# A change to a kernel

A Trainium2 kernel in raw Bass. Each change is traced through the code before it is run; then its result is given, and at the end why.

## The inputs

From the reference program:

~~~python
D_MODEL = 2048
BATCH = 1
SEQ = 512
DEPTH = 1
MEM_LEN = 256
HEAD_DIM = 128
N_CONV_GROUPS = 4
CONV_W = N_CONV_GROUPS * HEAD_DIM
CONV_K = 31
N_FOX_HEADS = 8
FOX_W = N_FOX_HEADS * HEAD_DIM
N_MEM_HEADS = 4
MEM_W = N_MEM_HEADS * HEAD_DIM
MIX_W = CONV_W + FOX_W + MEM_W
Q_BLOCK = 128
EPS = 1e-6
FORGET_BIAS_INIT = 2.0
SPLITS = (
    CONV_W,
    2 * CONV_W,
    3 * CONV_W,
    3 * CONV_W + FOX_W,
    3 * CONV_W + 2 * FOX_W,
    3 * CONV_W + 3 * FOX_W,
    3 * CONV_W + 3 * FOX_W + N_FOX_HEADS,
    3 * CONV_W + 4 * FOX_W + N_FOX_HEADS,
    3 * CONV_W + 4 * FOX_W + N_FOX_HEADS + MEM_W,
)
D_IN = 3 * CONV_W + 4 * FOX_W + N_FOX_HEADS + 2 * MEM_W
CHUNK = 64
MIX_WIDTH = D_MODEL
ATT_WIDTH = MIX_WIDTH // 2
HG_WIDTH = MIX_WIDTH - ATT_WIDTH
ATT_HEAD_DIM = 128
ATT_HEADS = ATT_WIDTH // ATT_HEAD_DIM
ATT_LEFT_CHUNKS = 8
ATT_BAND = ATT_LEFT_CHUNKS + 1
MAX_REL = 128
HG_EXPAND = 128
HG_HEADS = HG_WIDTH // HG_EXPAND
HG_KDIM = HG_EXPAND
def setup_inputs(seed=0):
    out = dict(first_inputs(seed))
    for name, value in second_inputs(seed + 1).items():
        if name != "x":
            out[name + "_2"] = value
    return out
def setup_inputs(seed=0):
    import zlib
    import numpy as np
    out = dict(_drawn_inputs(seed))
    spreads = {}
    factors = {'norm_g': 2.717,
     'mem_norm_g': 8.0,
     'b_f': 52.144,
     'conv_b': 7.751,
     'conv_ln_g': 5.496,
     'conv_ln_b': 8.0,
     'b_ada_2': 5.746,
     'q_norm_g_2': 8.0,
     'k_norm_g_2': 8.0,
     'rel_bias_2': 2.972,
     'lower_bounds_2': 2.842}
    for name, (base, spread) in spreads.items():
        noise = np.random.default_rng([zlib.crc32(name.encode()), seed]).standard_normal(out[name].shape)
        drawn = base * np.exp(spread * noise) if base else spread * noise
        out[name] = __import__('jax').numpy.asarray(drawn.astype(out[name].dtype))
    for name, factor in factors.items():
        out[name] = (out[name] * factor).astype(out[name].dtype)
    return out
~~~

## The kernel

This version passes the check below. Parts that the changes do not touch are left out, as marked.

~~~python
from contextlib import ExitStack
import concourse.bass as bass
from concourse import mybir
ALU = mybir.AluOpType
ACT = mybir.ActivationFunctionType
AX_X = mybir.AxisListType.X
F32 = mybir.dt.float32
F32R = mybir.dt.float32r
BF16 = mybir.dt.bfloat16
U16 = mybir.dt.uint16
P = 128
D = 2048
KT = D // P
S = 512
# ... lines 15 to 27 left out
NATT = 8
# ... lines 29 to 57 left out
TILE0 = {}
_t = 0
for _name, (_n, _w) in PHASES.items():
    TILE0[_name] = _t
# ... lines 62 to 75 left out
        self.sem, self.base, self.per = sem, {}, {}
# ... lines 77 to 84 left out
        self.eng, self.sem, self.n = eng, sem, 0
    def step(self, ins):
        self.n += 1
        ins.then_inc(self.sem, 1)
    def settle(self):
        if self.n:
            self.eng.wait_ge(self.sem, self.n)
# ... lines 92 to 97 left out
def build(nc, wt, ada, bias, xT, memT, pw, cols_d, consts_d, starts_d, masks_d, spill, c_row, cum_rows, out):
    ctx = ExitStack()
    with ctx:
        def sb(name, shape, dt=F32, stack=ctx):
            return stack.enter_context(nc.sbuf_tensor(name, shape, dt))
        def sem(name):
            return ctx.enter_context(nc.semaphore(name))
        act_hi = sb("act_hi", [P, KT, S], F32R)
        act_lo = sb("act_lo", [P, KT, S], F32R)
# ... lines 107 to 109 left out
        Y = sb("Y", [P, KT, S])
        raw = sb("raw", [P, 2, D])
        w_hi = sb("w_hi", [P, 2, D], F32R)
        w_lo = sb("w_lo", [P, 2, D], F32R)
# ... lines 114 to 118 left out
        mod = sb("mod", [P, 48])
# ... lines 120 to 122 left out
        gall = sb("gall", [P, KT])
# ... lines 124 to 127 left out
        ssq_a = sb("ssq_a", [P, S])
        ssq_b = sb("ssq_b", [P, S])
        r1 = sb("r1", [P, S])
        wk = sb("wk", [P, 4, S])
        ones_r = sb("ones_r", [P, P], F32R)
        ones, ident = consts[:, 0:P], consts[:, P:2 * P]
# ... lines 134 to 140 stand in the diff
        hP = mkv[:, 0, 0, :].rearrange("p (t n) -> p t n", t=2)
        hbk = mkv[:, 0, 2:4, :].rearrange("p a m -> p (a m)")
        with ExitStack() as early:
# ... lines 144 to 152 left out
        c_all = sb("c_all", [P, D], F32, first)
        cT = ssq_a
# ... lines 155 to 196 left out
        s_raw = [sem("s_raw0"), sem("s_raw1")]
# ... lines 198 to 202 left out
        w_hi_done = sem("w_hi_done")
        w_split = sem("w_split")
        proj_done = sem("proj_done")
        evac = [sem("evac0"), sem("evac1")]
        mem_split = sem("mem_split")
        moving = sem("moving")
        moving_hi = sem("moving_hi")
# ... lines 210 to 254 left out
        squares_ready = Count(sem("squares_ready"), out1=4)
        squares_added = Count(sem("squares_added"), out1=2)
        residual_tile = Count(sem("residual_tile"), out1=2)
# ... lines 258 to 273 left out
        scores_masked = Count(sem("scores_masked"), hg=1)
        kv_full = Count(sem("kv_full"), hg=2)
# ... lines 276 to 285 stand in the diff
                probsT_ready, value_ready, heads_full, heads_done, gate_in, gate_soft, gate_log, gate_sig,
                side_full, side_free, side_in, ln_ready, ln_soft, ln_log, ln_sig, pw_in, pw_full,
# ... lines 288 to 305 left out
        def tile_no(phase, i, j):
            return PHASES[phase][1] * i + (TILE0[phase] + j)
        def half(phase, i, j):
            return PHASES[phase][1] // 2 * i + (TILE0[phase] + j) // 2
        def slot(phase, j):
            return (TILE0[phase] + j) % 2
        def loop(eng, phase, body, peel=0, head=0, order=None):
            n = PHASES[phase][0]
            def once(i):
                if order is not None:
                    order.again()
                body(i)
                if order is not None:
                    order.settle()
            if order is not None:
                order.settle()
            for i in range(head):
                once(i)
            if n - peel - head > 1:
                with eng.Fori(head, n - peel) as i:
                    once(i)
            else:
                peel = n - head
            for i in range(n - peel, n):
                once(i)
        block = ctx.enter_context(nc.Block())
        @block.sync
        def _(sp):
            sp.dma_start(cols[:, :], cols_d).then_inc(s_cols, 16)
            for k in range(4):
                c = slice(k * S, (k + 1) * S)
                sp.dma_start(raw[:, 0, c], wt[0][:, c]).then_inc(s_first[k], 16)
                sp.dma_start(Y[:, k, :], xT[:, k, :]).then_inc(s_early[k], 16)
            sp.dma_start(raw[:, 1, :], wt[1]).then_inc(s_raw[1], 16)
            sp.dma_start(Y[:, 4:8, :], xT[:, 4:8, :]).then_inc(s_x[1], 16)
            sp.wait_ge(s_credits, 1)
            def load(phase, i, j, ahead=3):
# ... lines 343 to 345 left out
                sp.wait_ge(w_split, t + ahead)
                s = (TILE0[phase] + j + ahead) % 2
                sp.dma_start(raw[:, s, :], wt[t + ahead]).then_inc(s_raw[s], 16)
            load("quad", 0, 0, 2)
            for g in (2, 3):
                sp.dma_start(Y[:, 4 * g:4 * g + 4, :], xT[:, 4 * g:4 * g + 4, :]).then_inc(s_x[g], 16)
# ... lines 352 to 364 left out
            def ada_piece(g, slot):
# ... lines 366 to 369 left out
                sp.dma_start(ada_ring[:, slot, :], ada[g]).then_inc(s_ada[slot], 16)
# ... lines 371 to 387 left out
            def out1(i):
                for j in range(2):
                    load("out1", i, j)
                    ada_ahead("out1", i, j)
                    sp.wait_ge(residual_tile.sem, residual_tile.at("out1", i, j + 1))
                    sp.dma_start(spill[2 * i + j], Y[:, 2 * i + j, :]).then_inc(s_store[j], 16)
# ... lines 394 to 396 left out
            def att(i):
                sp.wait_ge(bias_used.sem, bias_used.at("att", i, 0))
                sp.dma_start(bt[:, :], bias[i]).then_inc(s_bias, 16)
# ... lines 400 to 404 left out
            loop(sp, "hg", lambda i: [load("hg", i, j) for j in range(4)])
# ... lines 406 to 410 left out
            def out2(i):
                for j in range(2):
# ... lines 413 to 415 left out
                    if not (isinstance(i, int) and i == 7):
                        sp.dma_start(stage2[:, j, :], spill[2 * i + (2 + j)]).then_inc(s_stage[j], 16)
            loop(sp, "out2", out2, peel=2)
            for j in range(2):
                sp.wait_ge(s_store[j], 16 * 16)
# ... lines 421 to 437 stand in the diff
                    mm(o, wh, lo[:, k, 0:n], start=False, stop=False)
                    last = mm(o, wl, hi[:, k, 0:n], start=False, stop=at == KT - 1)
                    if at == KT - 1:
                        last.then_inc(proj_done, 1)
                    elif used is not None:
                        last.then_inc(used, 1)
                    if hooks and at in hooks:
                        hooks[at]()
# ... lines 446 to 467 left out
            def quad():
                banks = (ps_s[:, 0, :], ps_s[:, 1, :], ps_t[:, 0, :], ps_t[:, 1, :])
                for k in range(KT):
# ... lines 471 to 473 left out
                    elif n == 0:
                        pe.wait_ge(w_split, TILE0["quad"] + g + 2)
                    pe.wait_ge(moving, 1 + k + 1)
                    if k == KT - 1:
                        side("xnorm", 0, 0, x_sum)
                    for m in range(4):
# ... lines 480 to 484 left out
                        if n == 3 and m == 3:
                            last.then_inc(proj_done, 1)
# ... lines 487 to 501 left out
            def scores(phase, i, t, q, k):
                pe.wait_ge(qk_ready.sem, qk_ready.at(phase, i, 1))
                pe.wait_ge(scores_free.sem, scores_free.at(phase, i, max(t - 1, 0)))
                w = P * (t + 1)
                mm(ps_s[:, t % 2, 0:w], q[:, t * P:(t + 1) * P], k[:, 0:w], start=True, stop=True,
                   skip_group_check=True).then_inc(scores_full.sem, 1)
# ... lines 508 to 578 left out
            project("gate", 0, 0, hooks={7: channel_sum(0)})
            project("gate", 0, 1, hooks={3: channel_sum(1)})
            project("gate", 0, 2)
            project("gate", 0, 3, used=x_used)
# ... lines 583 to 588 left out
                        last = mm(bank, pwt[:, c, m * P:(m + 1) * P], qkv[:, c, :], start=c == 0, stop=c == NCONV - 1)
                    last.then_inc(pw_full.sem, 1)
            late = [*range(4, KT), *range(4)]
# ... lines 592 to 599 stand in the diff
                mm(ps_x[:, :], ones, ssq_a[:, :], start=True, stop=False)
                pe.wait_ge(squares_ready.sem, squares_ready.at("out1", 7, 3))
                mm(ps_o[:, :], ones, wk[:, 3, :], start=False, stop=True).then_inc(norm2_sum, 1)
# ... lines 603 to 611 stand in the diff
                steps += [(j, k) for j in range(2) for k in range(LEAD, KT)]
# ... lines 613 to 619 stand in the diff
                    last = mm(ps_p[:, s, :], wl, act_hi[:, k, :], start=False, stop=k == KT - 1)
                    if k == KT - 1:
                        last.then_inc(proj_done, 1)
            def att(i):
                q, k, v = qkv2[:, 0, :], qkv2[:, 1, :], qkv2[:, 2, :]
                def square_sum(j):
# ... lines 626 to 632 stand in the diff
                    sums, scored = {4: lambda: square_sum(1)}, (10, 11, 14)
# ... lines 634 to 640 stand in the diff
                                            13: lambda: turn_probs("att", i, 1, tp2[:, 0, :]),
                                            14: lambda: turn_probs("att", i, 2, tp2[:, 0, :]),
                                            15: lambda: turn_probs("att", i, 3, tp2[:, 0, :])})
                weigh("att", i, 3, qkv2[:, 3, :], tp2[:, 1, :])
            loop(pe, "att", att, head=1)
            def hg(i):
# ... lines 647 to 700 left out
                project("hg", i, 3, hooks={0: level(4), 2: level(5), 4: level(6), 6: level(7),
                                           7: lambda: turn_value("hg", i, 1, hvT[:, :], QT),
                                           9: chunk_states, 10: turn_pairs, 13: within, 15: across},
                        used=h_used if isinstance(i, int) and i == 7 else None)
# ... lines 705 to 713 left out
        def _(act):
# ... lines 715 to 717 left out
            def split(phase, i, j, ahead=1):
                t = tile_no(phase, i, j) + ahead
                if isinstance(t, int) and t >= NTILES:
                    return
                s = (TILE0[phase] + j + ahead) % 2
                act.wait_ge(s_raw[s], 16 * (half(phase, i, j + ahead) + 1))
                act.wait_ge(proj_done, t if not isinstance(t, int) else max(t, 1))
                fn(w_hi[:, s, :], raw[:, s, :], ACT.Copy).then_inc(w_hi_done, 1)
# ... lines 726 to 738 left out
            def sigmoid(phase, i, j, k, src, dst):
                if src is None:
                    act.wait_ge(proj_done, tile_no(phase, i, j) + 2)
# ... lines 742 to 749 left out
            def x_hi(g):
                for k in range(4 * g, 4 * g + 4):
                    if g == 0:
                        act.wait_ge(s_first[k], 16)
                        c = slice(k * S, (k + 1) * S)
                        fn(w_hi[:, 0, c], raw[:, 0, c], ACT.Copy).then_inc(first_hi, 1)
# ... lines 756 to 758 left out
                    fn(act_hi[:, k, :], Y[:, k, :], ACT.Identity, scale=col("norm_g", k)).then_inc(moving_hi, 1)
            def x_squares(g):
                for k in range(4 * g, 4 * g + 4):
                    if k >= 2:
                        act.wait_ge(sq_y if k % 2 else sq_x, k // 2)
                    fn(wk[:, k % 2, :], Y[:, k, :], ACT.Square).then_inc(sqs, 1)
            def mem_highs(g):
                act.wait_ge(s_mem[g], 16)
                for k in range(4 * g, 4 * g + 4):
                    fn(mem_hi[:, k, :], mem_raw[:, k, :], ACT.Identity, scale=col("mem_norm_g", k)).then_inc(mem_high, 1)
# ... lines 769 to 803 left out
            rows(mem_norm, ps_x[:, 0:MEM], D, mem_total).then_inc(side_free.sem, 1)
# ... lines 805 to 813 left out
            def mem(i):
# ... lines 815 to 818 left out
                fn(mkv[:, 1, i, :], ps_x[:, 0:MEM], ACT.Copy).then_inc(side_free.sem, 1)
            loop(act, "mem", mem, head=1)
            act.wait_ge(proj_done, tile_no("mem", 3, 1) + 2)
            act.wait_ge(s_cum_rows, 16)
            act.dma_start(Y[:, 4:4 + NFOX, :], cum_rows.unsqueeze(0).broadcast_to([P, NFOX, S])).then_inc(s_cum_all, 16)
            act.wait_ge(s_c_row, 16)
            act.dma_start(c_all[:, :], c_row.rearrange("p k -> (p k)").unsqueeze(0).broadcast_to([P, D])).then_inc(
# ... lines 826 to 829 left out
            def memh(i):
# ... lines 831 to 833 left out
                fn(qkv[:, 3, 0:MEM], mkv[:, 1, i, :], ACT.Copy).then_inc(value_ready.sem, 1)
                act.wait_ge(max_ready.sem, max_ready.at("memh", i, 1))
                for t in range(QT):
                    e = fn(tp[:, 0, t * MEM:(t + 1) * MEM], ps_s[:, t // 2, t % 2 * MEM:(t % 2 + 1) * MEM], ACT.Exp,
                           bias=stat[:, 1, t:t + 1], accum_out=stat[:, 2, t:t + 1])
# ... lines 839 to 842 left out
                fn(stat[:, 4, 0:1], one_c, ACT.Copy).then_inc(exp_done.sem, 1)
                for j in range(MT):
                    act.wait_ge(probsT_full.sem, probsT_full.at("memh", i, j + 1))
                    fn(tp[:, 1, j * S:(j + 1) * S], ps_t[:, j, :], ACT.Copy).then_inc(probsT_ready.sem, 1)
# ... lines 847 to 853 left out
            fn(cn[:, :, :].rearrange("p t h -> p (t h)"), ps_x[:, 0:QT * NFOX], ACT.Copy).then_inc(side_free.sem, 1)
            def exps(phase, i, t, pr):
                act.wait_ge(max_ready.sem, max_ready.at(phase, i, t + 1))
                e = pr[:, CAUSAL[t]:CAUSAL[t] + P * (t + 1)]
                fn(e, e, ACT.Exp, bias=stat[:, 1, t:t + 1], accum_out=stat[:, 2, t:t + 1]).then_inc(exp_done.sem, 1)
            def probsT(phase, i, j, pt):
# ... lines 860 to 862 left out
                fn(pt[:, CAUSAL_T[j]:CAUSAL_T[j] + n], ps_t[:, j % 2, 0:n], ACT.Identity, scale=scale).then_inc(
                    probsT_ready.sem, 1)
            def value_out(phase, i, j, dst):
                act.wait_ge(proj_done, tile_no(phase, i, j) + 2)
                o.step(fn(dst, ps_p[:, slot(phase, j), :], ACT.Copy))
                o.settle()
                act.sem_inc(evac[slot(phase, j)], 1)
                act.sem_inc(value_ready.sem, 1)
            def value_turned(phase, i, k, dst):
                act.wait_ge(side_full.sem, side_full.at(phase, i, k))
                fn(dst, ps_x[:, :], ACT.Copy).then_inc(side_free.sem, 1)
# ... lines 874 to 892 left out
            for c in range(NCONV):
                fn(qkv[:, c, :], Y[:, c, :], ACT.Square).then_inc(ln_squares, 1)
# ... lines 895 to 898 left out
            def ln_silu(channels):
                for c in (*channels, channels[-1] + 1):
                    if c <= channels[-1]:
                        softplus(qkv[:, c, :], Y[:, c, :]).then_inc(ln_soft.sem, 1)
# ... lines 903 to 911 left out
            def y_hi(order_):
                for k in order_:
                    fn(act_hi[:, k, :], Y[:, k, :], ACT.Copy).then_inc(moving_hi, 1)
            act.wait_ge(heads_done.sem, heads_done.at("fox", 7, 1))
            for k in range(4, KT):
                if k == 10:
                    conv_gate(2)
                act.wait_ge(x_used, k + 1) if k < KT - 1 else act.wait_ge(proj_done, tile_no("out1", 0, 0) + 1)
                y_hi([k])
            conv_gate(3)
            split("out1", 0, 0)
# ... lines 923 to 925 left out
            def squares(i, j):
                act.wait_ge(residual_tile.sem, residual_tile.at("out1", i, j + 1))
                act.wait_ge(squares_added.sem, squares_added.at("out1", i, j))
                y, s = Y[:, 2 * i + j, :], j % 2
# ... lines 930 to 932 left out
            def out1(i):
                if not (isinstance(i, int) and i == 0):
                    split("out1", i, 0)
# ... lines 936 to 947 stand in the diff
            o.step(fn(wk[:, 2, :], ps_o[:, :], ACT.Ln, scale=1.0 / D, bias=col("eps_square")))
            o.settle()
            fn(wk[:, 2, :], wk[:, 2, :], ACT.Exp, scale=-0.5).then_inc(norm2_rows.sem, 1)
            for k in range(KT):
                if k == 2:
                    act.wait_ge(side_full.sem, side_full.at("norm2", 0, 1))
                    o.step(fn(r1[:, :], ps_x[:, :], ACT.Ln, scale=1.0 / D, bias=eps_c))
                    o.settle()
# ... lines 956 to 968 stand in the diff
                    if j == 0:
                        act.wait_ge(heads_done.sem, heads_done.at("att", i, 0))
                    src = ps_p[:, slot("att", j), :]
                    if isinstance(i, int) and j == 0:
                        src = qkv2[:, 0, :]
                        o.step(fn(src, ps_p[:, slot("att", j), :], ACT.Copy))
                        o.settle()
                        act.sem_inc(evac[slot("att", j)], 1)
                    o.step(fn(wk[:, 0, :], src, ACT.Square))
                    o.settle()
                    fn(sq2_hi[:, :], wk[:, 0, :], ACT.Copy).then_inc(squares_hi.sem, 1)
                def norm_rows(j):
                    act.wait_ge(side_full.sem, side_full.at("att", i, j + 1))
                    o.step(fn(wk[:, 1, :], ps_x[:, :], ACT.Ln, scale=1.0 / P, bias=eps_c))
                    o.settle()
# ... lines 984 to 990 stand in the diff
                    norm(0)
                    split("att", i, 1)
# ... lines 993 to 997 left out
                    exps("att", i, t, tp2[:, 0, :])
                value_out("att", i, 2, qkv2[:, 2, :])
                split("att", i, 3)
                exps("att", i, 3, tp2[:, 0, :])
# ... lines 1002 to 1006 left out
            def hg(i):
                split("hg", i, 0)
                act.wait_ge(proj_done, tile_no("hg", i, 0) + 2)
                softplus(wk[:, 1, :], ps_p[:, slot("hg", 0), :]).then_inc(gate_soft.sem, 1)
# ... lines 1011 to 1017 left out
                fn(hd[:, 0, :], wk[:, 0, :], ACT.Ln, scale=hcol[:, 1, bass.ds(i, 1)],
                   bias=hcol[:, 2, bass.ds(i, 1)]).then_inc(forget_log.sem, 1)
# ... lines 1020 to 1037 left out
                fn(hkn[:, :, :].rearrange("p t d -> p (t d)"), ps_x[:, :], ACT.Copy).then_inc(side_free.sem, 1)
# ... lines 1039 to 1044 left out
                if isinstance(i, int):
                    for k in range(KT - 1):
                        act.wait_ge(h_used, k + 1)
                        fn(act_hi[:, k, :], Y[:, k, :], ACT.Copy).then_inc(moving_hi, 1)
# ... lines 1049 to 1051 left out
                fn(sq3_hi[:, :], wk[:, 0, :], ACT.Copy).then_inc(squares_hi.sem, 1)
                if isinstance(i, int):
                    act.wait_ge(proj_done, tile_no("hg", i, 3) + 2)
                    softplus(wk[:, 2, :], ps_p[:, slot("hg", 3), :]).then_inc(gate_soft.sem, 1)
# ... lines 1056 to 1061 left out
                fn(ssq_a[:, :], ssq_a[:, :], ACT.Exp, scale=-0.5).then_inc(rms_rows.sem, 1)
# ... lines 1063 to 1066 left out
            act.wait_ge(proj_done, tile_no("out2", 0, 0) + 1)
            act.wait_ge(heads_done.sem, heads_done.at("hg", 7, 1))
            fn(act_hi[:, KT - 1, :], Y[:, KT - 1, :], ACT.Copy).then_inc(moving_hi, 1)
            def out2(i):
                if not (isinstance(i, int) and i == 0):
                    split("out2", i, 0)
                split("out2", i, 1)
            loop(act, "out2", out2, peel=1, head=1)
        @block.vector
        def _(dve):
            o = Order(dve, own["dve"])
            tt, ts, stt = dve.tensor_tensor, dve.tensor_scalar, dve.scalar_tensor_tensor
# ... lines 1079 to 1081 left out
            def split(phase, i, j, ahead=1):
                t = tile_no(phase, i, j) + ahead
                if isinstance(t, int) and t >= NTILES:
                    return
# ... lines 1086 to 1099 stand in the diff
                dve.wait_ge(gate_sig.sem, gate_sig.at(phase, i, k))
            dve.wait_ge(s_credits, 1)
            dve.wait_ge(s_cols, 16)
            def x_lo(g):
                for k in range(4 * g, 4 * g + 4):
                    if g == 0:
                        dve.wait_ge(first_hi, k + 1)
                        c = slice(k * S, (k + 1) * S)
                        last = tt(w_lo[:, 0, c], raw[:, 0, c], w_hi[:, 0, c].bitcast(F32), ALU.subtract)
                        last.then_inc(first_split, 1)
                    dve.wait_ge(moving_hi, 1 + k + 1)
                    stt(act_lo[:, k, :], Y[:, k, :], col("norm_g", k), act_hi[:, k, :].bitcast(F32), ALU.mult,
                        ALU.subtract).then_inc(moving, 1)
                if g == 0:
                    dve.wait_ge(first_split, 4)
                    dve.sem_inc(w_split, 1)
                    dve.sem_inc(w_hi_done, 1)
# ... lines 1117 to 1129 left out
            def log_sigmoid_z(phase, i, k, z, dst):
                dve.wait_ge(gate_soft.sem, gate_soft.at(phase, i, k))
                stt(dst, z, 0.0, dst, ALU.min, ALU.subtract).then_inc(gate_log.sem, 1)
                dve.wait_ge(gate_sig.sem, gate_sig.at(phase, i, k))
            def mem_lows(g):
                for k in range(4 * g, 4 * g + 4):
                    dve.wait_ge(mem_high, k + 1)
                    dve.wait_ge(mem_sq, k + 1)
                    stt(mem_lo[:, k, :], mem_raw[:, k, :], col("mem_norm_g", k), mem_hi[:, k, :].bitcast(F32), ALU.mult,
                        ALU.subtract).then_inc(mem_split, 1)
# ... lines 1140 to 1157 left out
            tt(hcol[:, 4, :], l1, hcol[:, 0, :], ALU.subtract).then_inc(conv_in, 1)
            banks = (ps_s[:, 0, :], ps_s[:, 1, :], ps_t[:, 0, :], ps_t[:, 1, :])
            dve.wait_ge(side_free.sem, side_free.at("xnorm", 0, 1))
            for n in range(2):
                dve.wait_ge(quad_done, 2 * n + 1)
                gate_z("quad", 0, n + 1, banks[2 * n], wk[:, 1, :])
                dve.wait_ge(proj_done, 5) if n else dve.wait_ge(quad_done, 2)
# ... lines 1165 to 1170 left out
            def conv(i):
# ... lines 1172 to 1174 left out
                dve.wait_ge(proj_done, tile_no("conv", i, 0) + 2)
# ... lines 1176 to 1182 left out
                dve.wait_ge(proj_done, tile_no("conv", i, 1) + 2)
# ... lines 1184 to 1187 left out
            dve.wait_ge(evac[slot("conv", 1)], half("conv", 1, 1) + 2)
# ... lines 1189 to 1200 left out
            dve.wait_ge(proj_done, tile_no("flog", 0, 0) + 2)
# ... lines 1202 to 1212 left out
            dve.tensor_tensor_scan(cT[0:NFOX, :], wk[0:NFOX, 3, :], wk[0:NFOX, 2, :], 0.0, ALU.mult,
                                   ALU.add).then_inc(side_in.sem, 1)
            def mem_value(i):
                s0 = slot("mem", 0)
                dve.wait_ge(proj_done, tile_no("mem", i, 0) + 2)
# ... lines 1218 to 1227 left out
            stt(c_act[:, :], col("c_2", 0, KT), 0.0, c_act[:, :], ALU.min, ALU.subtract).then_inc(gate_log.sem, 1)
# ... lines 1229 to 1308 left out
            def ada_step(phase, i, j):
                per, g0 = ADA_PER[phase], ADA_G0[phase]
                for n in range(sum(ADA_AT[phase][:j]), sum(ADA_AT[phase][:j + 1])):
                    w = ada_ring[:, n % 2, :]
                    dve.wait_ge(s_ada[n % 2], 8 * per * i + 16 * ((g0 + n) // 2 + 1))
                    dve.tensor_tensor_reduce(
                        out=w, in0=w, in1=c_all[:, n % 2 * ADA_PIECE:(n % 2 + 1) * ADA_PIECE], scale=1.0, scalar=0.0,
                        op0=ALU.mult, op1=ALU.add, accum_out=halves[:, n:n + 1]).then_inc(ada_used, 1)
# ... lines 1317 to 1326 left out
            def fox(i):
# ... lines 1328 to 1330 left out
                dve.wait_ge(proj_done, tile_no("fox", i, 0) + 2)
                do(stt(qkv[:, 0, :], ps_p[:, slot("fox", 0), :], SCALE, r1[:, :], ALU.mult, ALU.mult))
                dve.sem_inc(evac[slot("fox", 0)], 1)
# ... lines 1334 to 1337 left out
                dve.wait_ge(proj_done, tile_no("fox", i, 1) + 2)
                do(tt(qkv[:, 1, :], ps_p[:, slot("fox", 1), :], r1[:, :], ALU.mult))
                dve.sem_inc(evac[slot("fox", 1)], 1)
# ... lines 1341 to 1354 left out
                tt(Y[:, 4 + i, :], ps_o[:, :], wk[:, 3, :], ALU.mult).then_inc(heads_done.sem, 1)
# ... lines 1356 to 1359 left out
            def conv_z(j):
                dve.wait_ge(proj_done, tile_no("gate", 0, j) + 2)
                gate_z("gate", 0, j + 1, ps_p[:, slot("gate", j), :], wk[:, 1, :])
                dve.sem_inc(evac[slot("gate", j)], 1)
# ... lines 1364 to 1366 left out
            def channels_added(c4):
# ... lines 1368 to 1371 left out
                tt(wk[:, 3, :], wk[:, 3, :], c4[:, 3, :], ALU.add).then_inc(side_in.sem, 1)
# ... lines 1373 to 1395 left out
            def ln_silu(channels):
                for c in (*channels, channels[-1] + 1):
                    if c <= channels[-1]:
                        dve.wait_ge(ln_soft.sem, ln_soft.at("gate", 0, c + 1))
                        stt(qkv[:, c, :], Y[:, c, :], 0.0, qkv[:, c, :], ALU.min, ALU.subtract).then_inc(ln_log.sem, 1)
# ... lines 1401 to 1413 left out
            def y_lo(order_):
                for k in order_:
                    lows[0] += 1
                    dve.wait_ge(moving_hi, 1 + KT + lows[0])
                    tt(act_lo[:, k, :], Y[:, k, :], act_hi[:, k, :].bitcast(F32), ALU.subtract).then_inc(moving, 1)
# ... lines 1419 to 1433 left out
            do(tt(hcol[:, 5, :], hcol[:, 3, :], hcol[:, 4, :], ALU.add))
            do(dve.reciprocal(hcol[:, 5, :], hcol[:, 5, :]))
            do(tt(hcol[:, 0, :], hcol[:, 3, :], hcol[:, 5, :], ALU.mult))
            do(ts(hcol[:, 1, :], hcol[:, 0, :], -1.0, 1.0, ALU.mult, ALU.add))
            do(ts(hcol[:, 2, :], hcol[:, 0, :], LB_LEAST, None, ALU.max))
            do(ts(gall[:, :], mod[:, KT:2 * KT], 1.0, None, ALU.add))
            do(tt(gall[:, :], gall[:, :], col("norm_g_2", 0, KT), ALU.mult))
            tt(c_act[:, :], col("final_g", 0, KT), col("final_g", 0, KT), ALU.mult).then_inc(gain_square, 1)
            do(tt(gall[:, :], gall[:, :], col("final_g", 0, KT), ALU.mult))
            do(ts(hcol[:, 6, 0:1], col("q_norm_g_2"), SCALE, None, ALU.mult))
            def out1(i):
                for j in range(2):
                    s = slot("out1", j)
# ... lines 1447 to 1452 stand in the diff
                    o.settle()
# ... lines 1454 to 1477 stand in the diff
                dve.wait_ge(squares_hi.sem, squares_hi.at(phase, i, j + 1))
                tt(lo, wk[:, 0, :], hi.bitcast(F32), ALU.subtract).then_inc(side_in.sem, 1)
            def att(i):
                def normed(j, gcol):
                    dve.wait_ge(rms_rows.sem, rms_rows.at("att", i, j + 1))
                    s = slot("att", j)
                    if isinstance(i, int) and j == 0:
                        do(stt(qkv2[:, j, :], qkv2[:, j, :], gcol, wk[:, 1, :], ALU.mult, ALU.mult))
                    else:
                        do(stt(qkv2[:, j, :], ps_p[:, s, :], gcol, wk[:, 1, :], ALU.mult, ALU.mult))
# ... lines 1488 to 1490 left out
                def add_bias(t, e):
                    w = P * (t + 1)
                    n = min(w, 2 * P)
                    if w > n:
# ... lines 1495 to 1501 stand in the diff
                    square_lo("att", i, 0, sq2_hi[:, :], sq2_lo[:, :])
                    split("att", i, 1)
# ... lines 1504 to 1514 left out
                dve.wait_ge(max_ready.sem, max_ready.at("att", i, 4))
# ... lines 1516 to 1519 left out
                dve.wait_ge(heads_full.sem, heads_full.at("att", i, 1))
                tt(Y[:, i, :], ps_o[:, :], wk[:, 3, :], ALU.mult).then_inc(heads_done.sem, 1)
            loop(dve, "att", att, head=1, order=o)
            o.settle()
            o.again()
            do(dve.memset(hA[:, :, :], 0.0))
            do(dve.memset(hP[:, :, :], 0.0))
# ... lines 1527 to 1533 stand in the diff
                square_lo("hg", i, 0, sq3_hi[:, :], sq3_lo[:, :])
                y2_lo(range(11, KT - 1))
                s, t = slot("hg", 3), tile_no("out2", 0, 1)
                w = slot("out2", 1)
                dve.wait_ge(gate_soft.sem, gate_soft.at("hg", i, 3))
                stt(wk[:, 2, :], ps_p[:, s, :], 0.0, wk[:, 2, :], ALU.min, ALU.subtract).then_inc(gate_log.sem, 1)
                dve.wait_ge(s_raw[w], 16 * (half("out2", 0, 1) + 1))
                dve.wait_ge(proj_done, t)
                dve.tensor_copy(w_hi[:, w, :], raw[:, w, :]).then_inc(w_hi_done, 1)
                dve.wait_ge(rms_rows.sem, rms_rows.at("hg", i, 1))
                do(stt(wk[:, 0, :], ps_o[:, :], col("hg_norm_g_2"), ssq_a[:, :], ALU.mult, ALU.mult))
# ... lines 1545 to 1547 left out
                tt(Y[:, 8 + i, :], wk[:, 0, :], wk[:, 3, :], ALU.mult).then_inc(heads_done.sem, 1)
                dve.wait_ge(w_hi_done, t + 2)
                tt(w_lo[:, w, :], raw[:, w, :], w_hi[:, w, :].bitcast(F32), ALU.subtract).then_inc(w_split, 1)
            def hg(i):
# ... lines 1552 to 1561 left out
                dve.tensor_tensor_scan(hb[:, :], starts[:, :], hd[:, 0, :], 0.0, ALU.mult, ALU.add).then_inc(decay_ready.sem, 1)
                dve.wait_ge(decay_ready.sem, decay_ready.at("hg", i, 1))
                do(tt(hbk, hb[:, :], wk[:, 1, :], ALU.add))
                def diff(n):
                    d = hd[:, n % 2, :]
                    if n == 0:
                        r = blocks(hb[:, :], HCHUNK)[:, :, HCHUNK - 1:HCHUNK].broadcast_to([P, NCH, HCHUNK])
                        tt(blocks(d, HCHUNK), blocks(hbk, HCHUNK), r, ALU.subtract).then_inc(level_diff.sem, 1)
# ... lines 1570 to 1577 left out
                    tt(right_halves(d, h), right_halves(hb[:, :], h), r, ALU.subtract).then_inc(level_diff.sem, 1)
# ... lines 1579 to 1633 left out
                tt(Y[:, 8 + i, :], wk[:, 2, :], wk[:, 3, :], ALU.mult).then_inc(heads_done.sem, 1)
# ... lines 1635 to 1639 left out
            def out2(i):
                for j in range(2):
# ... lines 1642 to 1648 left out
                    dve.wait_ge(proj_done, tile_no("out2", i, j) + 2)
# ... lines 1650 to 1656 left out
        def _(pool):
# ... lines 1658 to 1663 left out
            pool.sem_inc(s_raw[0], 16)
# ... lines 1665 to 1674 left out
            for k in range(KT):
# ... lines 1676 to 1683 left out
                else:
# ... lines 1685 to 1687 left out
                    o.step(tt(mem_total, mem_total, mem_norm, ALU.add))
                    o.settle()
                    pool.sem_inc(mem_added, 1)
            def out1(i):
                for j in range(1 if isinstance(i, int) and i == 7 else 2):
                    pool.wait_ge(squares_ready.sem, squares_ready.at("out1", i, 2 * j + 2))
                    o.step(tt(ssq_a[:, :], ssq_a[:, :], wk[:, j, :], ALU.add))
                    o.step(tt(ssq_b[:, :], ssq_b[:, :], wk[:, 2 + j, :], ALU.add))
# ... lines 1696 to 1705 stand in the diff
                    pool.wait_ge(level_exps.sem, level_exps.at("hg", i, n + 1))
                    h = HALVES[n - 1]
# ... lines 1708 to 1714 left out
            loop(pool, "hg", hg, order=o)
            pool.wait_ge(level_in.sem, level_in.at("hg", 7, NLEV - 1))
def _tiles(np, w, starts):
    out = np.zeros((len(starts), P, KT, P), np.float32)
    for n, s in enumerate(starts):
        c = w[:, s:min(s + P, w.shape[1])] if not isinstance(s, tuple) else w[:, s[0]:s[1]]
        out[n, :, :, :c.shape[1]] = c.reshape(KT, P, c.shape[1]).transpose(1, 0, 2)
    return out.reshape(len(starts), P, D)
def kernel(**inputs):
# ... lines 1724 to 1786 left out
    bias = np.empty((NATT, P, 2 * P + 1), np.float32)
# ... lines 1788 to 1814 left out
~~~

## The check

Each version is built for the chip and then run in the instruction-level simulator with its race detector on. The run must end, and the outputs must be finite and agree with the reference within bounds. A version can fail by a data race, a semaphore race, a deadlock, NaN or inf, wrong values, a read of memory that it has not written, or a refusal by the build. The simulator fills memory that was never written with NaN and refuses most reads of bytes that still belong to an earlier tile.

## Change 1, to the kernel above

~~~diff
--- before.py
+++ after.py
@@ -134,7 +134,7 @@
         causal_b = masks[:, 0, :]
         def col(name, k=0, n=1):
             return cols[:, COLS[name][0] + k:COLS[name][0] + k + n]
-        h_ring = ((wk[:, 0, :], ssq_a[:, :]), (wk[:, 1, :], wk[:, 3, :]))
+        h_ring = (wk[:, 0, :], wk[:, 1, :], ssq_a[:, :], wk[:, 3, :])
         one_c, eps_c = col("one"), col("eps")
         mkv = sb("mkv", [P, 2, NMEMH, MEM])
         ada_ring = mkv[:, :, :, :].rearrange("p a h m -> p a (h m)")
@@ -276,10 +276,13 @@
         states_ready = Count(sem("states_ready"), hg=1)
         s_out = sem("s_out")
         s_starts = sem("s_starts")
-        h_full = sem("h_full")
         x_used = sem("x_used")
         h_used = sem("h_used")
-        h_odd = sem("h_odd")
+        o_used = sem("o_used")
+        quarter_hi = sem("quarter_hi")
+        quarter_split = sem("quarter_split")
+        half_hi = sem("half_hi")
+        half_split = sem("half_split")
         credited = [w_hi_done, w_split, proj_done, *evac, moving, moving_hi] + [
             c.sem for c in (
                 qk_ready, scores_full, scores_free, max_ready, exp_done, probs_ready, probsT_full,
@@ -421,17 +424,21 @@
         @block.tensor
         def _(pe):
             mm = pe.matmul
-            def project(phase, i, j, hi=act_hi, lo=act_lo, n=S, order=range(KT), hooks=None, use=None, used=None):
+            def project(phase, i, j, hi=act_hi, lo=act_lo, n=S, order=range(KT), hooks=None, use=None, used=None,
+                        halved=False):
                 s = slot(phase, j)
-                pe.wait_ge(w_split, tile_no(phase, i, j) + 2)
+                if halved:
+                    pe.wait_ge(half_split, 1)
+                else:
+                    pe.wait_ge(w_split, tile_no(phase, i, j) + 2)
                 pe.wait_ge(evac[s], half(phase, i, j) + 1)
                 for at, k in enumerate(order):
                     if use == "y":
                         pe.wait_ge(moving, 1 + KT + at + 1)
-                    elif use == "h":
-                        pe.wait_ge(h_odd, at // 2 + 1) if at % 2 else pe.wait_ge(moving, 1 + 2 * KT + at // 2 + 1)
+                    elif halved and at == KT // 2:
+                        pe.wait_ge(w_split, tile_no(phase, i, j) + 2)
                     elif use == "y2":
-                        pe.wait_ge(moving, 1 + 2 * KT + KT // 2 + at + 1)
+                        pe.wait_ge(moving, 1 + 3 * KT + at + 1)
                     wh, wl = w_hi[:, s, k * P:(k + 1) * P], w_lo[:, s, k * P:(k + 1) * P]
                     o = ps_p[:, s, 0:n]
                     mm(o, wh, hi[:, k, 0:n], start=at == 0, stop=False)
@@ -592,8 +599,11 @@
             def out1(i):
                 first = isinstance(i, int) and i == 0
                 project("out1", i, 0, order=late, use="y", hooks={10: pointwise} if first else None)
-                project("out1", i, 1, order=late, use="y")
-            loop(pe, "out1", out1, head=1)
+                if isinstance(i, int) and i == 7:
+                    project("out1", i, 1, used=o_used)
+                else:
+                    project("out1", i, 1, order=late, use="y")
+            loop(pe, "out1", out1, head=1, peel=1)
             def both_sums():
                 pe.wait_ge(squares_added.sem, squares_added.at("out1", 7, 1))
                 mm(ps_o[:, :], ones, ssq_b[:, :], start=True, stop=False)
@@ -603,9 +613,9 @@
                 pe.wait_ge(squares_ready.sem, squares_ready.at("out1", 7, 4))
                 return mm(ps_x[:, :], ones, wk[:, 1, :], start=False, stop=True)
             side("norm2", 0, 0, both_sums)
-            LEAD = 10
+            LEAD = 13
             def first_pair():
-                pe.wait_ge(w_split, tile_no("att", 0, 1) + 2)
+                pe.wait_ge(w_split, tile_no("att", 0, 0) + 2)
                 for j in range(2):
                     pe.wait_ge(evac[slot("att", j)], half("att", 0, j) + 1)
                 steps = [(j, k) for k in range(LEAD) for j in range(2)]
@@ -613,7 +623,11 @@
                 for j, k in steps:
                     s = slot("att", j)
                     if j == 0:
-                        pe.wait_ge(h_odd, k // 2 + 1) if k % 2 else pe.wait_ge(moving, 1 + 2 * KT + k // 2 + 1)
+                        pe.wait_ge(moving, 1 + 2 * KT + k + 1)
+                    elif k == 12:
+                        pe.wait_ge(w_split, tile_no("att", 0, 1) + 2)
+                    elif k % 4 == 0:
+                        pe.wait_ge(quarter_split, k // 4 + 1)
                     wh, wl = w_hi[:, s, k * P:(k + 1) * P], w_lo[:, s, k * P:(k + 1) * P]
                     mm(ps_p[:, s, :], wh, act_hi[:, k, :], start=k == 0, stop=False)
                     mm(ps_p[:, s, :], wh, act_lo[:, k, :], start=False, stop=False)
@@ -626,7 +640,7 @@
                     side("att", i, j, sum_rows(sq2_hi[:, :], sq2_lo[:, :], "att", i, j))
                 if isinstance(i, int):
                     first_pair()
-                    sums, scored = {1: lambda: square_sum(0), 6: lambda: square_sum(1)}, (11, 12, 15)
+                    sums, scored = {3: lambda: square_sum(0), 9: lambda: square_sum(1)}, (13, 14, 15)
                 else:
                     project("att", i, 0)
                     project("att", i, 1, hooks={4: lambda: square_sum(0)})
@@ -634,7 +648,8 @@
                 project("att", i, 2, hooks={**sums,
                                             scored[0]: lambda: scores("att", i, 0, q, k),
                                             scored[1]: lambda: scores("att", i, 1, q, k),
-                                            scored[2]: lambda: scores("att", i, 2, q, k)})
+                                            scored[2]: lambda: scores("att", i, 2, q, k)},
+                        halved=isinstance(i, int))
                 project("att", i, 3, hooks={1: lambda: scores("att", i, 3, q, k),
                                             4: lambda: turn_value("att", i, 2, v, QT),
                                             12: lambda: turn_probs("att", i, 0, tp2[:, 0, :]),
@@ -936,12 +951,20 @@
                     squares(i, -1)
                 split("out1", i, 1)
                 squares(i, 0)
+                if isinstance(i, int) and i == 7:
+                    act.wait_ge(s_raw[1], 16 * (half("att", 0, 1) + 1))
+                    for q in range(3):
+                        act.wait_ge(o_used, 4 * q + 4)
+                        c = slice(q * S, (q + 1) * S)
+                        fn(w_hi[:, 1, c], raw[:, 1, c], ACT.Copy).then_inc(quarter_hi, 1)
             act.wait_ge(gain_square, 1)
             o.step(fn(c_act[:, :], c_act[:, :], ACT.Ln, bias=eps_c))
             o.settle()
             o.step(fn(c_act[:, :], c_act[:, :], ACT.Exp, scale=0.5))
-            loop(act, "out1", out1, head=1, order=o)
+            loop(act, "out1", out1, head=1, peel=1, order=o)
             squares(8, -1)
+            act.wait_ge(proj_done, tile_no("out1", 7, 1) + 2)
+            fn(w_hi[:, 1, 3 * S:4 * S], raw[:, 1, 3 * S:4 * S], ACT.Copy).then_inc(w_hi_done, 1)
             o.settle()
             o.again()
             act.wait_ge(norm2_sum, 1)
@@ -956,13 +979,7 @@
                     act.sem_inc(side_free.sem, 1)
                     o.step(fn(r1[:, :], r1[:, :], ACT.Exp, scale=-0.5))
                 act.wait_ge(norm2_tiles.sem, norm2_tiles.at("norm2", 0, k + 1))
-                h = h_ring[k % 2][k // 2 % 2]
-                if k % 2 == 0:
-                    fn(act_hi[:, k, :], h, ACT.Identity, bias=mod[:, k:k + 1]).then_inc(moving_hi, 1)
-                else:
-                    o.step(fn(h, h, ACT.Identity, bias=mod[:, k:k + 1]))
-                    o.settle()
-                    fn(act_hi[:, k, :], h, ACT.Copy).then_inc(h_full, 1)
+                fn(act_hi[:, k, :], h_ring[k % 4], ACT.Identity, bias=mod[:, k:k + 1]).then_inc(moving_hi, 1)
             def att(i):
                 def norm(j):
                     act.wait_ge(proj_done, tile_no("att", i, j) + 2)
@@ -984,7 +1001,10 @@
                     act.sem_inc(side_free.sem, 1)
                     fn(wk[:, 1, :], wk[:, 1, :], ACT.Exp, scale=-0.5).then_inc(rms_rows.sem, 1)
                 if isinstance(i, int):
-                    split("att", i, 1)
+                    act.wait_ge(s_raw[0], 16 * (half("att", 0, 2) + 1))
+                    act.wait_ge(proj_done, tile_no("att", 0, 0) + 2)
+                    fn(w_hi[:, 0, 0:D // 2], raw[:, 0, 0:D // 2], ACT.Copy).then_inc(half_hi, 1)
+                    fn(w_hi[:, 0, D // 2:D], raw[:, 0, D // 2:D], ACT.Copy).then_inc(w_hi_done, 1)
                     norm(0)
                 else:
                     split("att", i, 0)
@@ -1086,14 +1106,9 @@
                 s = (TILE0[phase] + j + ahead) % 2
                 dve.wait_ge(w_hi_done, t + 2)
                 tt(w_lo[:, s, :], raw[:, s, :], w_hi[:, s, :].bitcast(F32), ALU.subtract).then_inc(w_split, 1)
-            def split_whole(phase, i, j, ahead=1):
-                t = tile_no(phase, i, j) + ahead
-                s = (TILE0[phase] + j + ahead) % 2
-                dve.wait_ge(s_raw[s], 16 * (half(phase, i, j + ahead) + 1))
-                dve.wait_ge(proj_done, t)
-                dve.tensor_copy(w_hi[:, s, :], raw[:, s, :]).then_inc(w_hi_done, 1)
-                dve.wait_ge(w_hi_done, t + 2)
-                tt(w_lo[:, s, :], raw[:, s, :], w_hi[:, s, :].bitcast(F32), ALU.subtract).then_inc(w_split, 1)
+            def split_part(s, c, done, n, count):
+                dve.wait_ge(done, n)
+                tt(w_lo[:, s, c], raw[:, s, c], w_hi[:, s, c].bitcast(F32), ALU.subtract).then_inc(count, 1)
             def log_sigmoid(phase, i, j, k, dst):
                 dve.wait_ge(gate_soft.sem, gate_soft.at(phase, i, k))
                 stt(dst, ps_p[:, slot(phase, j), :], 0.0, dst, ALU.min, ALU.subtract).then_inc(gate_log.sem, 1)
@@ -1447,6 +1462,9 @@
                     if not (isinstance(i, int) and i + j == 0):
                         split("out1", i, j)
                     ada_step("out1", i, j)
+                    if isinstance(i, int) and i + j == 8:
+                        for q in range(3):
+                            split_part(1, slice(q * S, (q + 1) * S), quarter_hi, q + 1, quarter_split)
                     dve.wait_ge(proj_done, tile_no("out1", i, j) + 2)
                     dve.wait_ge(s_stage[j], 16 * i + 16)
                     o.step(tt(Y[:, 2 * i + j, :], ps_p[:, s, :], stage1[:, j, :], ALU.add))
@@ -1454,24 +1472,28 @@
                     dve.sem_inc(evac[s], 1)
                     dve.sem_inc(residual_tile.sem, 1)
                 ada_out("out1", i)
-            loop(dve, "out1", out1, head=1, order=o)
+            loop(dve, "out1", out1, head=1, peel=1, order=o)
             o.settle()
             o.again()
-            split_whole("att", 0, 0)
+            split_part(1, slice(3 * S, 4 * S), w_hi_done, tile_no("att", 0, 1) + 2, w_split)
             dve.wait_ge(norm2_rows.sem, norm2_rows.at("norm2", 0, 1))
-            def h_lo(k):
-                dve.wait_ge(moving_hi, 1 + 2 * KT + k // 2 + 1)
-                stt(act_lo[:, k, :], h_ring[0][k // 2 % 2], mod[:, k:k + 1], act_hi[:, k, :].bitcast(F32), ALU.add,
-                    ALU.subtract).then_inc(moving, 1)
-            for k in range(KT):
+            def h_scaled(k):
                 if k == 1:
                     dve.wait_ge(side_full.sem, side_full.at("norm2", 0, 1))
                 if k >= 4:
-                    dve.wait_ge(h_odd, k // 2 - 1) if k % 2 else dve.wait_ge(moving, 1 + 2 * KT + k // 2 - 1)
-                stt(h_ring[k % 2][k // 2 % 2], Y[:, k, :], gall[:, k:k + 1], wk[:, 2, :], ALU.mult, ALU.mult).then_inc(
+                    dve.wait_ge(moving, 1 + 2 * KT + k - 3)
+                stt(h_ring[k % 4], Y[:, k, :], gall[:, k:k + 1], wk[:, 2, :], ALU.mult, ALU.mult).then_inc(
                     norm2_tiles.sem, 1)
-                if k % 2:
-                    h_lo(k - 1)
+            def h_lo(k):
+                dve.wait_ge(moving_hi, 1 + 2 * KT + k + 1)
+                stt(act_lo[:, k, :], h_ring[k % 4], mod[:, k:k + 1], act_hi[:, k, :].bitcast(F32), ALU.add,
+                    ALU.subtract).then_inc(moving, 1)
+            h_scaled(0)
+            h_scaled(1)
+            for k in range(KT):
+                h_lo(k)
+                if k + 2 < KT:
+                    h_scaled(k + 2)
             for j in range(2):
                 dve.wait_ge(s_store[j], 16 * 8)
             def square_lo(phase, i, j, hi, lo):
@@ -1495,7 +1517,8 @@
                         o.step(ts(e[:, 0:w - n], ps_s[:, t % 2, 0:w - n], bt[:, 2 * P:2 * P + 1], None, ALU.add))
                     return tt(e[:, w - n:w], ps_s[:, t % 2, w - n:w], bt[:, 2 * P - n:2 * P], ALU.add)
                 if isinstance(i, int):
-                    split("att", i, 1)
+                    split_part(0, slice(0, D // 2), half_hi, 1, half_split)
+                    split_part(0, slice(D // 2, D), w_hi_done, tile_no("att", 0, 2) + 2, w_split)
                     square_lo("att", i, 0, sq2_hi[:, :], sq2_lo[:, :])
                 else:
                     split("att", i, 0)
@@ -1527,7 +1550,7 @@
             dve.wait_ge(s_starts, 16)
             def y2_lo(tiles):
                 for k in tiles:
-                    dve.wait_ge(moving_hi, 1 + 2 * KT + KT // 2 + k + 1)
+                    dve.wait_ge(moving_hi, 1 + 3 * KT + k + 1)
                     tt(act_lo[:, k, :], Y[:, k, :], act_hi[:, k, :].bitcast(F32), ALU.subtract).then_inc(moving, 1)
             def last_head(i):
                 y2_lo(range(11))
@@ -1696,10 +1719,6 @@
                     o.settle()
                     pool.sem_inc(squares_added.sem, 1)
             loop(pool, "out1", out1, peel=1, order=o)
-            for n in range(KT // 2):
-                pool.wait_ge(h_full, n + 1)
-                tt(act_lo[:, 2 * n + 1, :], h_ring[1][n % 2], act_hi[:, 2 * n + 1, :].bitcast(F32),
-                   ALU.subtract).then_inc(h_odd, 1)
             def hg(i):
                 pool.wait_ge(query_ready.sem, query_ready.at("hg", i, 1))
                 for n in range(1, NLEV):
~~~

### Trace

1. Hunks in order.
- `h_ring` becomes four flat slots: wk0, wk1, ssq_a, wk3.
- Semaphores `h_full` and `h_odd` go; `o_used`, `quarter_hi`, `quarter_split`, `half_hi`, `half_split` come.
- PE `project`: `halved` waits `half_split` first and `w_split` at k=8; "h" use is dropped; "y2" base becomes 1+3*KT.
- PE out1 is peeled by one; its tile (7,1) runs in natural order with `used=o_used`.
- `first_pair`: LEAD 13, first wait on att tile 0 only, quarter waits for j=1.
- PE att hooks: sums at 3 and 9, scores at 13, 14, 15, `halved` for the peeled head.
- ACT out1(7): three quarter copies into w_hi slot 1; the fourth after the loop; the h loop becomes one copy per tile; att(0) makes w_hi slot 0 in halves.
- DVE: `split_whole` is replaced by `split_part`; quarter lows in out1(7) before the j=1 result; fourth quarter after the loop; h loop reworked; att(0) splits slot 0 in halves; y2 base.
- Pool: the odd-tile subtract loop goes.

2. Slot parity. `first_pair` has j=0 and j=1, and ACT writes `w_hi[:, 1, c]` for att(0,1) under `s_raw[1]`. out1(7,1) needs to be in slot 1 also, as two tiles later. `slot` is (TILE0+j)%2; out1 and att each need even TILE0. `out2` uses slot("out2",1) and half is taken throughout, but PHASES is left out. ACT's wait for the first quarter is `s_raw[1], 16 * (half("att", 0, 1) + 1)`; if att's TILE0 were odd, half("att",0,1) would be slot 0's count. The author's `split_part(0, ...)` for att(0,2) agrees with the even choice. Call T = tile_no("att",0,0), even; out1(7,1) = T-1 in slot 1, out1(7,0) = T-2 in slot 0. att(0,1)=T+1 is slot 1, and att(0,0)=T is slot 0.

3. Does raw slot 1 hold tile T+1 in time? The sync load `load("out1", i, j)` with ahead=3 waits `w_split >= t+3`, where t = tile_no. For out1(7,0), t=T-2: wait w_split >= T+1, load tile T+1 into slot 1. Proj waits `w_split >= tile+2`, so w_split reaches tile+2 when that tile is split; T+1 means tile T-1 is split, raw slot 1 free. That comes before out1(7,1) projects. Load of T+2 into slot 0 (out1(7,1)) waits w_split >= T+2, tile T split. Good. ACT's wait on s_raw[1] is therefore satisfiable inside out1(7).

4. Quarters against the reader of w_hi slot 1. Tile T-1's projection reads `w_hi[:, 1, k*P..]` and w_lo for k in natural order, with `last.then_inc(used, 1)` for k=0..14. Quarter q covers columns q*512, k=4q..4q+3; the wait is o_used >= 4q+4, that is 4, 8, 12. The k=3 last matmul reads wl, and matmuls complete in program order, so wh and wl of k<=4q+3 are read. Natural order with no `use` wait: act_lo tiles all waited in out1(0..6) by PE itself. Does `order=late` matter? No, a sum in another order only.
At k=15 proj_done rises; the fourth quarter waits `proj_done >= tile_no(7,1)+2` = T+1. proj_done is tile+2 when a tile is finished (as in DVE waits). Good. o_used totals 15, unused afterwards.
w_lo quarter: DVE waits quarter_hi >= q+1, which follows o_used; w_lo for those k is free also.

5. ACT order in out1(7): split(7,0) for T-1; squares(7,-1); split(7,1) for T: s=0, waits proj_done >= T, tile T-2 finished; w_hi slot 0 written. squares(7,0) waits residual_tile at (7,1) — tile (7,0) stored by DVE. Then quarters. After: squares(8,-1) waits residual_tile for out1(7,1).
DVE out1(7): j=0: split(7,0) gives T-1 w_lo; ada; wait proj_done T (tile T-2); result. j=1: split(7,1): tile T, w_hi_done >= T+2; then quarter parts for `i + j == 8`; i=7, j=1 only in an int trip; i+j==8 only there. With peel=1, i=7 is int. Then proj wait, result, residual. ACT quarters need only PE and s_raw; squares(7,0) precedes them and DVE has raised its residual before j=1. squares also waits squares_added for (7,0), from Pool, which waits squares_ready of (6,...) etc. No cycle.
PE out1(7,1) waits w_split T+1 and evac for slot 1, from (6,1). Fine.
The loop helper: head=1, peel=1, n=8: Fori(1,7). Pool already used peel=1 and sync loops symbolic; registers per engine are independent. `Order` again/settle per trip is per body; the quarters are outside `o`.

6. w_hi_done counts. Tile T: ACT split in out1(7,1) gives w_hi_done T+2. Was T previously counted by that same split? Yes, split("out1",7,1) ahead=1 is T. Then tile T+1: the fourth quarter copy increments w_hi_done to T+3; DVE waits `w_hi_done >= tile_no("att",0,1)+2` = T+3. It increments w_split to T+3. Previously split_whole did the same once. Tile T+2: second half increments w_hi_done to T+4; DVE waits tile_no("att",0,2)+2 = T+4; w_split T+4. Counts match.
Was the old `split("att", i, 1)` the tile T+2? ahead=1 gives T+2. Yes. The following `split("att", i, 1)` in the else branches is untouched by the int case on ACT; but on DVE there is a context line after the diff's if/else: `square_lo(...)` then `split("att", i, 1)` in the else branch, by its place after `split("att", i, 0)`. The listing's ACT `norm(0); split("att", i, 1)` is likewise the else. Fine.

7. Is w_hi_done wait by DVE for quarter three ordered? w_hi_done increments all by ACT (and DVE for out2). ACT runs in order; the fourth quarter is ACT's next increment. Quarters 0-2 of w_hi must have completed before PE reads them: PE waits quarter_split 1, 2, 3 at k=0, 4, 8 for j=1, DVE waited quarter_hi. k=12 waits w_split T+3. k=0: `elif k % 4 == 0` for j=1 only, since the if is `j == 0`. Each step with j=1 has waits: k=0→1, 4→2, 8→3, 12→w_split. Steps order: lead (j,k) k<13 alternating, then tiles 13..15 for j=0, then j=1. At k=13-15 j=0 waits moving. For j=1, k=13.. covered.
j=0 waits w_split T+2. Good.

8. PSUM: ps_p slots s0, s1 each await evac. `evac[1]` for out1(7,1) comes from DVE. Start flags k=0 per bank; separate banks, as ps_p[:, s, :] is 512 fp32.

9. h loop. moving_hi base: 1+KT (x: KT) + y KT → 1+2*KT. Was it 1+2KT before: same. Now 16 increments each on moving_hi and moving, base for y2 1+3KT. y2 uses on PE: `1 + 3*KT + at + 1`; DVE matches. ACT's high copies for y2 just increment. Other readers of moving in left-out lines, for instance hg's or mem's? h is fully waited in first_pair; lines 446-467 are left out. `credited` keeps moving, moving_hi; removed h_full and h_odd were not in the printed list. `use="h"` is used nowhere in the printed calls.

10. Run it: DVE h_scaled(0): wk0; h_scaled(1): waits side_full norm2 (both_sums finished reading), writes wk1. Then h_lo(0) waits moving_hi 2KT+2: ACT k=0 waits norm2_tiles 1, writes act_hi 0. h_scaled(2): k=2 → ssq_a. h_scaled(3) → wk3. both_sums reads ssq_a, wk3, ssq_b, wk1. Is ssq_a protected? h_scaled(1)'s wait precedes, yes. h_scaled(0) writes wk0: read by Pool's adds and not by both_sums; previously slot 0 was also wk0 at k=0 before the wait. Reader of wk0: Pool `wk[:, j, :]` j=0 in (7,0); norm2_rows follows norm2_sum, which follows squares_added("out1",7,1). Fine.
ACT at k=2 waits side_full, makes r1 and side_free; same as before. DVE does not depend on r1.
Slot reuse: h_scaled(k) for k>=4 waits `moving >= 1+2KT+k-3`, i.e. h_lo(k-4) done. h_lo(k-4) waited moving_hi, so ACT has read the slot too. k=4 is called at loop trip 2 after h_lo(2): moving k-3=1. Fine. Last: k=15 at trip 13, waits for lo of 11. No deadlock.
ACT k waits norm2_tiles k+1; h_scaled runs two ahead. ACT `norm2_tiles.at("norm2", 0, k+1)` unchanged.
act_hi/act_lo k overwritten while out1(7,1) still reads? norm2_rows follows norm2_sum after squares, after proj_done of T-1. ACT act_hi k=0 is after norm2. Fine.

11. Race detector: h_lo reads mod and h_ring written by DVE itself. DVE's own h_scaled(k) write to its own h_lo(k) read: moving_hi wait came via ACT after norm2_tiles. Closed. Previously odd tiles biased in place by ACT; now `stt(..., ADD, SUBTRACT)` computes (h+mod)-hi as even ones did.
`mod` and gall are ready as before; ACT reads mod unchanged.

12. ssq_a, wk3 after the loop: ACT att norm(0) writes wk0 (`fn(wk[:, 0, :], src, Square)`) and wk1 by norm_rows. h slots wk0 last holds k=12, wk1 k=13. Last readers: ACT itself and DVE h_lo(12), h_lo(13). ACT's wait `proj_done >= T+2` comes after PE's `moving` wait for k=15, so all `h_lo` are done. Closed by that chain.

13. att(0) halves. ACT waits s_raw[0] for T+2 and proj_done >= T+2 (tile T finished reading slot 0), copies columns 0:1024 then 1024:2048. DVE splits on half_hi 1 and w_hi_done T+4. PE project(att,0,2) waits half_split 1 for k<8 and w_split T+4 at k=8, exactly column 1024. ACT then does norm(0), which releases evac[0]; PE needs that for tile T+2, and the wait on PE before it is for tile T. `square_sum(0)` at hook 3 needs `square_lo`, which follows the DVE halves that depend on ACT only. `square_sum(1)` at 9 and scores at 13 follow in dependency order; the middle ACT and DVE lines of att are left out.

14. Could a DMA overwrite raw slot 1 while DVE's quarters 0-2 still read it? The load of T+3 waits w_split >= T+3, attached to DVE's fourth quarter, not to quarters 0-2. The VectorE queue is strict FIFO by the Trainium skill's PSUM page, and an update attached to an instruction fires on its completion. Moreover the quarters come before a full residual trip with `o.settle()`, itself a completion wait on a later instruction. For the slot 0 halves the two splits are back to back, the second follows the first in the same stream, and raw's first half is read at its start. ACT's reads are covered by half_hi and w_hi_done. The page on VectorE warns of stale same-engine reads, not of an earlier read outliving a later instruction's completion.

15. Removed waits: Pool no longer touches h_ring or act_lo; its later hg work waits query_ready, far after. The sources of the DVE subtracts are SBUF at partition 0, so the operands stay legal. Three more semaphores net and no new memory; the full semaphore total cannot be formed.

16. Weighing: the counts T+3, T+4 and 1+3*KT agree on both sides, ring reuse is guarded by `moving`, and quarter overwrites by `o_used`. The riskiest new access is ACT's write of `w_hi[:, 1, c]` while tile T-1 is still being multiplied; `act.wait_ge(o_used, 4 * q + 4)` closes it. Residual doubt is in step 14 and in the unseen att lines. The forecast is a pass.

Verdict before the run: it passes the check (chance of passing: 80 in 100).

### Result

The version failed with a data race.

~~~text
RaceCondition: Single-core race (core 0)
READ(raw) without proper synchronization with prior op WRITE(raw) that updates s_raw0 to 656, but this READ only waited on s_raw0 >= 640. The prior op is SDMA packets on HWDGE queue of SP (qSPDynamicHW) engines 0,1,2,3,4,5,6,7,8,9,10,11,12,13,14,15 (#228 on engine 0).
Prior Instruction I-422 :  SP DMACopy out=[dt.float32@raw_set:[[4096, 128], [1, 2048]], R64[SP_bcreg0_lo:SP_bcreg0_hi]] in=[dt.float32@wt_dram_set:R[SP_tmp_420][[2048, 128], [1, 2048]], R64[SP_bcreg0_lo:SP_bcreg0_hi]] queue=qSPDynamicHW mode=Copy oob_is_err=True cce_op=AluOpType.bypass single_packet=False ant_dge_precooked=True  update:S[s_raw0]+=16
Current Instruction I-4660 : ACT Activation wait:S[proj_done]>=79 out=[dt.float32r@w_hi_set:[[4096, 128], [1, 1024]]] in=[dt.float32@raw_set:[[4096, 128], [1, 1024]], 0, 1, 0] func=ActivationFunctionType.Copy  update:S[half_hi]++1
~~~

## Trying a fix

Step 2 assumed an even T. In the message the reader's `proj_done` wait of 79 is `tile_no("att", 0, 0) + 2`, so T is 77, odd. Tile 78, not 79, is in slot 0 at `s_raw0` 640; the DMA raising it to 656 loads tile 80. The repair swaps both hard-coded slots: quarters to 0, halves to 1.

~~~diff
--- before.py
+++ after.py
@@ -953,9 +953,9 @@
                 squares(i, 0)
                 if isinstance(i, int) and i == 7:
-                    act.wait_ge(s_raw[1], 16 * (half("att", 0, 1) + 1))
+                    act.wait_ge(s_raw[0], 16 * (half("att", 0, 1) + 1))
                     for q in range(3):
                         act.wait_ge(o_used, 4 * q + 4)
                         c = slice(q * S, (q + 1) * S)
-                        fn(w_hi[:, 1, c], raw[:, 1, c], ACT.Copy).then_inc(quarter_hi, 1)
+                        fn(w_hi[:, 0, c], raw[:, 0, c], ACT.Copy).then_inc(quarter_hi, 1)
             act.wait_ge(gain_square, 1)
             o.step(fn(c_act[:, :], c_act[:, :], ACT.Ln, bias=eps_c))
@@ -965,5 +965,5 @@
             squares(8, -1)
             act.wait_ge(proj_done, tile_no("out1", 7, 1) + 2)
-            fn(w_hi[:, 1, 3 * S:4 * S], raw[:, 1, 3 * S:4 * S], ACT.Copy).then_inc(w_hi_done, 1)
+            fn(w_hi[:, 0, 3 * S:4 * S], raw[:, 0, 3 * S:4 * S], ACT.Copy).then_inc(w_hi_done, 1)
             o.settle()
             o.again()
@@ -1002,8 +1002,8 @@
                     fn(wk[:, 1, :], wk[:, 1, :], ACT.Exp, scale=-0.5).then_inc(rms_rows.sem, 1)
                 if isinstance(i, int):
-                    act.wait_ge(s_raw[0], 16 * (half("att", 0, 2) + 1))
+                    act.wait_ge(s_raw[1], 16 * (half("att", 0, 2) + 1))
                     act.wait_ge(proj_done, tile_no("att", 0, 0) + 2)
-                    fn(w_hi[:, 0, 0:D // 2], raw[:, 0, 0:D // 2], ACT.Copy).then_inc(half_hi, 1)
-                    fn(w_hi[:, 0, D // 2:D], raw[:, 0, D // 2:D], ACT.Copy).then_inc(w_hi_done, 1)
+                    fn(w_hi[:, 1, 0:D // 2], raw[:, 1, 0:D // 2], ACT.Copy).then_inc(half_hi, 1)
+                    fn(w_hi[:, 1, D // 2:D], raw[:, 1, D // 2:D], ACT.Copy).then_inc(w_hi_done, 1)
                     norm(0)
                 else:
@@ -1465,5 +1465,5 @@
                     if isinstance(i, int) and i + j == 8:
                         for q in range(3):
-                            split_part(1, slice(q * S, (q + 1) * S), quarter_hi, q + 1, quarter_split)
+                            split_part(0, slice(q * S, (q + 1) * S), quarter_hi, q + 1, quarter_split)
                     dve.wait_ge(proj_done, tile_no("out1", i, j) + 2)
                     dve.wait_ge(s_stage[j], 16 * i + 16)
@@ -1476,5 +1476,5 @@
             o.settle()
             o.again()
-            split_part(1, slice(3 * S, 4 * S), w_hi_done, tile_no("att", 0, 1) + 2, w_split)
+            split_part(0, slice(3 * S, 4 * S), w_hi_done, tile_no("att", 0, 1) + 2, w_split)
             dve.wait_ge(norm2_rows.sem, norm2_rows.at("norm2", 0, 1))
             def h_scaled(k):
@@ -1518,6 +1518,6 @@
                     return tt(e[:, w - n:w], ps_s[:, t % 2, w - n:w], bt[:, 2 * P - n:2 * P], ALU.add)
                 if isinstance(i, int):
-                    split_part(0, slice(0, D // 2), half_hi, 1, half_split)
-                    split_part(0, slice(D // 2, D), w_hi_done, tile_no("att", 0, 2) + 2, w_split)
+                    split_part(1, slice(0, D // 2), half_hi, 1, half_split)
+                    split_part(1, slice(D // 2, D), w_hi_done, tile_no("att", 0, 2) + 2, w_split)
                     square_lo("att", i, 0, sq2_hi[:, :], sq2_lo[:, :])
                 else:
~~~

Tile 78 is now read from slot 0 after `s_raw[0]` reaches 640, and tile 79 from slot 1 after `s_raw[1]` reaches 640. Tile 80 is loaded into slot 0 only at `w_split` 80, after the last quarter. `o_used` follows tile 76 in slot 0, and `proj_done` 79 frees slot 1. No count or space changes. The remaining risks are the left-out att lines and the reads of quarters 0 to 2, which rest on in-order completion. A pass is likely. Chance of passing: 84 in 100.

The patched version passed the check.

The pass confirms the parity: the literal slots now match what `slot` gives for tiles 78 and 79. The patched version was not run on a chip. The patch cures the fault, adds no wait and gives up neither the quarters nor the halves. All ten edits were run together, so none is proven alone. The literals still rest on an odd `TILE0["att"]`; another phase length before att could break them again.

## Why change 1 failed

The rule that decides the case is the code's: a tile's slot is its tile number modulo 2, as `slot` computes it from `TILE0`. A wait on one slot's load semaphore does not vouch for a later load into either slot. In the printed lines the earlier kernel used literal slots only for the first two tiles, and took those of out1's and att's tiles from `TILE0`.

A chip would be harmed: ACT could read a slot while a load is filling it, and the Trainium skill's DMA page says that only the full increment means landed data. Order alone would not have helped, because the literals also picked the wrong tiles.

The trace in hindsight. Step 2 went wrong. It wrote "The author's `split_part(0, ...)` for att(0,2) agrees with the even choice", using the suspect literal as proof, after naming the odd case itself.

The parity could be counted beforehand. `D_IN` gives 12 + 32 + 1 + 8 = 53 tiles, the one being the eight-column forget projection, seen as `tile_no("flog", 0, 0)`. `PHASES` is left out, but the `mem` phase likely adds 4 × 2 and `out1` 8 × 2, which gives 77, the number that the message bears out.

Steps 3, 4, 5, 7, 8, 13 and 14 inherit the error. Step 3 puts T+1 in slot 1; it goes to slot 0. Step 4 has the quarters overwrite the tile being multiplied, but tile 76 is in slot 0, and slot 1 holds the weights of att(0,0). Step 5 has the split of tile T write slot 0 and out1(7,1) wait for slot 1's evacuation, and step 8 gives out1(7,1) `evac[1]`; tile 77 is in slot 1, and tile 76's semaphore is `evac[0]`. Step 7 lets the quarter waits cover the reads of j=1, but PE reads tile 78 from slot 0, which the failing quarters did not write. It also names only out2 for DVE's increments of `w_hi_done`, while `x_lo` raises it from DVE too. Step 13 puts tiles 77 and 79 in slot 0 and has `norm(0)` release `evac[0]`; both tiles are in slot 1, and `norm(0)` releases `evac[1]`. Step 14 examined the load of T+3, which is tile 80, but placed it in slot 1.

Step 16 matched counts without matching the slots. Its claim that `o_used` closes the quarter overwrites is false for the failing version, where `o_used` counts reads of slot 0 and the quarters write slot 1. In the patched version both are slot 0, and the claim holds.

To carry over. When a change writes a literal ring slot where the code computed it from a running tile number, add up the tiles of all earlier phases, including any odd one, and check the parity for each literal. A wait value that fits both semaphores of a pair proves nothing about which slot was loaded.
